# A change to a kernel

A Trainium2 kernel in Tile. Each change is traced through the code before it is run; then its result is given, and at the end why.

## The inputs

From the reference program:

~~~python
D_MODEL = 1024
BATCH = 1
SEQ = 256
DEPTH = 2
BRANCH_WIDTH = 512
N_BRANCHES = 3
SWA_Q_HEADS = 8
SWA_KV_HEADS = 2
SWA_GROUP = SWA_Q_HEADS // SWA_KV_HEADS
SWA_HEAD_DIM = BRANCH_WIDTH // SWA_Q_HEADS
WINDOW = 128
N_BUCKETS = 32
MAX_DISTANCE = 128
CONV_CHANNELS = BRANCH_WIDTH
CONV_WIDTH = 31
MLA_HEADS = 8
MLA_Q_RANK = 256
MLA_KV_RANK = 128
MLA_NOPE_DIM = 64
MLA_ROPE_DIM = 32
MLA_V_DIM = BRANCH_WIDTH // MLA_HEADS
ROPE_THETA = 10000.0
Q_BLOCK = 128
D_FF = 4 * D_MODEL
EPS = 1e-6
NEG_INF = -1e30
IN_SPLIT_SIZES = (
    SWA_Q_HEADS * SWA_HEAD_DIM,
    SWA_KV_HEADS * SWA_HEAD_DIM,
    SWA_KV_HEADS * SWA_HEAD_DIM,
    2 * CONV_CHANNELS,
    MLA_Q_RANK,
    MLA_KV_RANK,
    MLA_ROPE_DIM,
    N_BRANCHES * D_MODEL,
)
IN_COLS = sum(IN_SPLIT_SIZES)
IN_SPLIT_POINTS = tuple(sum(IN_SPLIT_SIZES[: i + 1]) for i in range(len(IN_SPLIT_SIZES) - 1))
kernel_name = "hybrid_swa_conformer_mla_gated_block"
_drawn_inputs = setup_inputs
def setup_inputs(seed: int = 0) -> dict:
    key = jax.random.key(seed)
    ks = jax.random.split(key, 20)
    f32 = jnp.float32
    def nrm(k, shape, scale):
        return jax.random.normal(k, shape, f32) * scale
    def gain(k, shape):
        return 1.0 + 0.05 * jax.random.normal(k, shape, f32)
    return {
        "x": nrm(ks[0], (BATCH, SEQ, D_MODEL), 1.0),
        "positions": jnp.broadcast_to(jnp.arange(SEQ, dtype=jnp.int32), (BATCH, SEQ)),
        "rel_bias": nrm(ks[1], (N_BUCKETS, SWA_Q_HEADS), 0.5),
        "g_final": gain(ks[2], (D_MODEL,)),
        "g_mix": gain(ks[3], (DEPTH, D_MODEL)),
        "w_in": nrm(ks[4], (DEPTH, D_MODEL, IN_COLS), D_MODEL ** -0.5),
        "swa_sinks": nrm(ks[5], (DEPTH, SWA_Q_HEADS), 0.5),
        "g_q_norm": gain(ks[6], (DEPTH, MLA_Q_RANK)),
        "w_q_up": nrm(ks[7], (DEPTH, MLA_Q_RANK, MLA_HEADS * (MLA_NOPE_DIM + MLA_ROPE_DIM)), MLA_Q_RANK ** -0.5),
        "g_kv_norm": gain(ks[8], (DEPTH, MLA_KV_RANK)),
        "w_kv_up": nrm(ks[9], (DEPTH, MLA_KV_RANK, MLA_HEADS * (MLA_NOPE_DIM + MLA_V_DIM)), MLA_KV_RANK ** -0.5),
        "w_dw": nrm(ks[10], (DEPTH, CONV_WIDTH, 1, CONV_CHANNELS), CONV_WIDTH ** -0.5),
        "b_dw": nrm(ks[11], (DEPTH, CONV_CHANNELS), 0.02),
        "g_conv_ln": gain(ks[12], (DEPTH, CONV_CHANNELS)),
        "b_conv_ln": nrm(ks[13], (DEPTH, CONV_CHANNELS), 0.02),
        "w_branch": nrm(ks[14], (DEPTH, N_BRANCHES, BRANCH_WIDTH, D_MODEL), BRANCH_WIDTH ** -0.5),
        "w_out": nrm(ks[15], (DEPTH, D_MODEL, D_MODEL), D_MODEL ** -0.5),
        "g_mlp": gain(ks[16], (DEPTH, D_MODEL)),
        "w_up": nrm(ks[17], (DEPTH, D_MODEL, D_FF), D_MODEL ** -0.5),
        "w_down": nrm(ks[18], (DEPTH, D_FF, D_MODEL), D_FF ** -0.5),
    }
def setup_inputs(seed=0):
    import zlib
    import numpy as np
    out = dict(_drawn_inputs(seed))
    spreads = {}
    factors = {'swa_sinks': 7.841, 'g_q_norm': 8.0, 'g_kv_norm': 5.112, 'b_dw': 3.004, 'b_conv_ln': 6.497}
    for name, (base, spread) in spreads.items():
        noise = np.random.default_rng([zlib.crc32(name.encode()), seed]).standard_normal(out[name].shape)
        drawn = base * np.exp(spread * noise) if base else spread * noise
        out[name] = __import__('jax').numpy.asarray(drawn.astype(out[name].dtype))
    for name, factor in factors.items():
        out[name] = (out[name] * factor).astype(out[name].dtype)
    return out
~~~

## The kernel

This version passes the check below. Parts that the changes do not touch are left out, as marked.

~~~python
import heapq
from contextlib import ExitStack, contextmanager
import numpy as np
import concourse.bacc as bacc
import concourse.bass as bass
import concourse.tile as tile
from concourse import mybir
from concourse._compat import with_exitstack
F32 = mybir.dt.float32
F32R = mybir.dt.float32r
BF16 = mybir.dt.bfloat16
I32 = mybir.dt.int32
AF = mybir.ActivationFunctionType
ALU = mybir.AluOpType
AX = mybir.AxisListType
PSUM = bass.MemoryType.PSUM
P = 128
DEPTH, S, D, DFF = 2, 256, 1024, 4096
EPS = 1e-6
NEG = -1e30
QA, KA, UB, GB, CQ, CKV, GATE = 0, 512, 768, 1280, 1792, 2048, 2208
GMIX, GMLP, BDW, GLN, BLN, GQ, GKV, NVEC = 0, 8, 16, 20, 24, 28, 30, 31
C_ID, C_FOLD, C_MASK, C_BLK, C_FREQ, C_TURN, C_SIGN, C_MID, C_HALF, NCONST = (
    0, 128, 256, 512, 544, 545, 546, 547, 548, 549)
LAST = 4
START, WINDOW, WINDOW_COLUMNS = 0.55, 3.4133, 3150.0
SCALE_C = float(96 ** -0.5)
SLOTS = {
# ... lines 29 to 33 left out
SPLIT = {
# ... lines 35 to 37 left out
EVAC = {
# ... lines 39 to 41 left out
PLACE = {
# ... lines 43 to 45 left out
K = {"bias": 10, "dist": -4, "small": 5, "rope": -17}
# ... lines 47 to 50 left out
PATIENCE = {"PE": 0.0, "ACT": 0.001, "DVE": 0.006, "POOL": 0.0, "DMA": 0.0}
FLOOR = {"rope": 12.0, "dist": 20.0}
# ... lines 53 to 72 left out
    lo, hi = np.array(first)[b], np.array(last)[b]
# ... lines 74 to 76 left out
class View:
    __slots__ = ("tile", "ap", "chain")
    def __init__(self, t, ap, chain=()):
        self.tile, self.ap, self.chain = t, ap, chain
    def _via(self, name, *args, **kw):
        return View(self.tile, getattr(self.ap, name)(*args, **kw), self.chain + ((name, args, kw),))
    def __getitem__(self, index):
        return self._via("__getitem__", index)
    def rearrange(self, pattern, **kw):
        return self._via("rearrange", pattern, **kw)
    def unsqueeze(self, axis):
        return self._via("unsqueeze", axis)
    def to_broadcast(self, shape):
        return self._via("to_broadcast", shape)
    def bitcast(self, dtype):
        return self._via("bitcast", dtype)
    @property
    def shape(self):
        return self.ap.shape
    @property
    def dtype(self):
        return self.ap.dtype
    def free_size(self):
        return self.ap.free_size()
    def box(self):
        size = mybir.dt.size(self.ap.dtype)
# ... lines 103 to 105 left out
        run, steps = 1, []
# ... lines 107 to 119 left out
    def real(self):
        a = self.tile.place()
        for name, args, kw in self.chain:
            a = getattr(a, name)(*args, **kw)
        return a
class VTile:
    def __init__(self, plan, shape, dtype, name, tag, pool, real=None):
        self.plan, self.shape, self.dtype, self.name, self.tag, self.pool, self.got = plan, shape, dtype, name, tag, pool, real
        self.row_bytes = int(np.prod(shape[1:])) * mybir.dt.size(dtype)
        self.psum = pool == "psum"
        self.log, self.left, self.held, self.seq = [], 0, real is not None, None
    def place(self):
        if self.got is None:
            bufs = SLOTS["sm"] if self.pool == "small" else SLOTS[self.tag]
            self.got = self.plan.pools[self.pool].tile(self.shape, self.dtype, name=self.name, tag=self.tag, bufs=bufs)
        return self.got
class Key:
    __slots__ = ("pos", "terms")
    def __init__(self, pos, **terms):
        self.pos, self.terms = float(pos), terms
    def __add__(self, n):
        return Key(self.pos + n, **self.terms)
    def value(self):
        return self.pos + sum(f * K[name] for name, f in self.terms.items())
class Op:
    __slots__ = ("engine", "key", "rank", "calls", "cost", "columns", "dma", "floor", "after", "next", "wait", "ready", "tiles",
                 "first", "end")
LATENCY = {
# ... lines 148 to 153 left out
class Plan:
    def __init__(self, tc, pools):
        self.tc, self.pools = tc, pools
        self.ops, self.key, self.joined, self.names, self.floor = [], Key(0), None, 0, 0.0
        self.shapes = bacc.Bacc("TRN2", target_bir_lowering=False, num_devices=1)
    def tile(self, shape, dtype, name, tag=None, pool="sbuf", real=None):
        self.names += 1
        t = VTile(self, shape, dtype, name, tag or name, pool, real)
        return View(t, self.shapes.dram_tensor(f"v{self.names}", shape, dtype, kind="Internal").ap())
    @contextmanager
    def at(self, key):
        old, self.key = self.key, key if isinstance(key, Key) else Key(key)
        yield
        self.key = old
    @contextmanager
    def not_before(self, us):
        self.floor = us
        yield
        self.floor = 0.0
    @contextmanager
    def together(self):
        self.joined = []
        yield
        self.joined = None
    def add(self, engine, call, cost, reads, writes, columns=0.0):
# ... lines 179 to 212 left out
    def place(self):
# ... lines 214 to 231 left out
        order = []
        while True:
            best = None
            for e, ops in avail.items():
                now, mine = clock[e], None
                for op in ops:
                    t = max(op.ready, now)
                    taken = {}
                    for v in op.tiles:
                        if not v.held:
                            slots = free.setdefault((v.pool, v.tag), [0.0] * (SLOTS["sm"] if v.pool == "small" else SLOTS[v.tag]))
                            n = taken.get((v.pool, v.tag), 0)
                            taken[v.pool, v.tag] = n + 1
                            if n >= len(slots) or v.seq != turn.get((v.pool, v.tag), 0) + n:
                                break
                            t = max(t, heapq.nsmallest(n + 1, slots)[n])
                    else:
                        c = (t + PATIENCE[e] * op.rank, op.rank, rank[op], t)
                        if mine is None or c < mine[0]:
# ... lines 251 to 258 left out
            for v in op.tiles:
                if not v.held:
                    heapq.heappop(free[v.pool, v.tag])
                    turn[v.pool, v.tag] = v.seq + 1
                    v.held = True
            end = t + op.cost
            if op.engine == "PE":
# ... lines 266 to 275 left out
            for v in op.tiles:
                v.left -= 1
                if not v.left and v.got is None:
                    heapq.heappush(free[v.pool, v.tag], end + (2.0 if op.dma else 0.25 if v.psum else 0.15))
            for n in op.next:
                n.ready = max(n.ready, end + n.after[op])
                n.wait -= 1
                if not n.wait:
                    avail[n.engine].append(n)
        assert len(order) == len(self.ops), (len(order), len(self.ops))
        self.order, self.estimate = order, max(clock.values())
        with self.tc.manual_schedule():
            for op in order:
                for call in op.calls:
                    call()
class Engine:
    def __init__(self, plan, name, engine):
        self.plan, self.name, self.engine = plan, name, engine
    def __getattr__(self, op):
        fn = getattr(self.engine, op)
        def call(*args, **kw):
            if op == "activation":
                kw.update(zip(("out", "in_", "func"), args))
            elif op == "memset":
                kw.update(zip(("out", "value"), args))
            writes = [v for k, v in kw.items() if k in ("out", "accum_out") and isinstance(v, View)]
            reads = [v for k, v in kw.items() if k not in ("out", "accum_out") and isinstance(v, View)]
            def issue():
                real = {k: v.real() if isinstance(v, View) else v for k, v in kw.items()}
                if op == "memset":
                    return fn(real["out"], real["value"])
                return fn(**real)
            self.plan.add(self.name, issue, getattr(self, "cost_" + self.name.lower())(op, kw), reads, writes,
                          self.columns(op, kw) if self.name == "PE" else 0.0)
        return call
    @staticmethod
    def columns(op, kw):
        w = kw["in_"] if op == "transpose" else kw["lhsT"]
        passes = 2 if op == "transpose" else 4 if w.dtype == F32 else 1
        return kw["out"].free_size() * (w.shape[0] / P) ** 2 * kw["out"].shape[0] / P * passes
    @staticmethod
    def cost_pe(op, kw):
        n = kw["out"].free_size()
        if op == "transpose":
            return 2 * n / 2400 + 0.002
        passes = 4 if kw["lhsT"].dtype == F32 else 1
        if passes == 4 and n <= 2:
            return 0.21
        if kw["lhsT"].free_size() == 64:
            return 0.14 if passes == 4 else 0.08
        return passes * max(n, 55) / 2400 + 0.003
    @staticmethod
    def cost_dve(op, kw):
        src = kw.get("in_", kw.get("in0"))
        n = (src if op == "tensor_reduce" else kw["out"]).free_size()
        if op in ("tensor_copy", "tensor_scalar") and src.tile.psum is False:
            n /= 2 if mybir.dt.size(src.dtype) == 4 else 4
        pointers = sum(isinstance(kw.get(k), View) for k in ("scalar", "scalar1", "scalar2"))
        return n / 960 + 0.068 + 0.061 * pointers
    @staticmethod
    def cost_act(op, kw):
        n = kw["out"].free_size()
        pointers = sum(isinstance(kw.get(k), View) for k in ("scale", "bias", "accum_out"))
        if n == 1 and kw.get("func") in (AF.Sin, AF.Exp):
            return 1.38
        return n / 1200 + (0.052 if kw["in_"].tile.psum else 0.093) + 0.093 * pointers
    @staticmethod
    def cost_pool(op, kw):
        n = kw["out"].free_size()
        if kw.get("op") == ALU.pow:
            return 0.23 + 0.2 * n
        return n * 2.1 / 960 + 0.1
    @staticmethod
    def cost_dma(op, kw):
        v = kw["out"] if isinstance(kw["out"], View) else kw["in_"]
        return max(v.free_size() * v.shape[0] * mybir.dt.size(v.dtype) / (352e3 if v.shape[0] == P else 230e3), 0.5)
@with_exitstack
def trunk(ctx: ExitStack, tc: tile.TileContext, A, out):
    nc = tc.nc
    const = ctx.enter_context(tc.tile_pool(name="const", bufs=1))
    pools = {
        "sbuf": ctx.enter_context(tc.tile_pool(name="sbuf", bufs=1)),
        "small": ctx.enter_context(tc.tile_pool(name="small", bufs=4)),
        "psum": ctx.enter_context(tc.tile_pool(name="psum", bufs=1, space=PSUM)),
    }
    scratch = ctx.enter_context(tc.tile_pool(name="scratch", bufs=1, space=bass.MemoryType.DRAM))
    plan = Plan(tc, pools)
    T, V, SC = Engine(plan, "PE", nc.tensor), Engine(plan, "DVE", nc.vector), Engine(plan, "ACT", nc.scalar)
    G, Q = Engine(plan, "POOL", nc.gpsimd), Engine(plan, "DMA", nc.sync)
    def keep(shape, dtype, name):
        return plan.tile(shape, dtype, name, real=const.tile(shape, dtype, name=name))
    def slab(dt, name, tag):
        return plan.tile([P, 4, 256], dt, name, tag)
    def two_parts():
        return plan.tile([P, 4, 2, S], F32R, "xp", "x")
    def row(name):
        return plan.tile([P, S], F32, name, "row")
    def tiny(n, name):
        return plan.tile([P, n], F32, name, pool="small")
    def bank(tag):
        return plan.tile([P, 512], F32, "bank_" + tag, tag, "psum")
    def bc(v, n, axis=1):
        a = v.unsqueeze(axis)
        shape = list(a.shape)
        shape[axis] = n
        return a.to_broadcast(shape)
    plan.key = Key(-50)
    cst = keep([P, NCONST], F32, "cst")
    x2 = keep([P, 2, D], F32, "x2")
    x = [x2[:, t, :] for t in range(2)]
    xin = A["x"].rearrange("o (t p) d -> p (o t) d", p=P)
    def load_x(c):
        Q.dma_start(out=x2[:, :, c * 256:(c + 1) * 256], in_=xin[:, :, c * 256:(c + 1) * 256])
    load_x(0)
    Q.dma_start(out=cst[:, C_ID:C_ID + P], in_=A["consts"][:, C_ID:C_ID + P])
    vec = keep([P, DEPTH * NVEC], F32, "vec")
    Q.dma_start(out=vec, in_=A["vecs"])
    for c in range(1, 4):
        plan.key = Key(-20.5 + c)
        load_x(c)
    plan.key = Key(-18.5, small=1)
    posb = keep([P, S], I32, "posb")
    Q.dma_start(out=posb, in_=A["positions"].broadcast_to([P, S]))
    Q.dma_start(out=cst[:, P:], in_=A["consts"][:, P:])
    posc = keep([P, 2], I32, "posc")
    Q.dma_start(out=posc, in_=A["positions"].rearrange("o (t p) -> p (o t)", p=P))
    relb = keep([P, 8], F32, "relb")
    for k in range(4):
        Q.dma_start(out=relb[32 * k:32 * (k + 1)], in_=A["rel_bias"])
    wdw = keep([P, DEPTH, 4, 31], F32, "wdw")
    Q.dma_start(out=wdw, in_=A["w_dw"])
    sink = keep([P, DEPTH * 8], F32, "sink")
    Q.dma_start(out=sink, in_=A["swa_sinks"].rearrange("(o l) h -> o (l h)", o=1).broadcast_to([P, DEPTH * 8]))
    plan.key = Key(-45)
    ident = cst[:, C_ID:C_ID + P]
    mask_pd = cst[:, C_MASK:C_MASK + 2 * P]
    identb = keep([P, P], BF16, "identb")
    maskb = keep([P, P], BF16, "maskb")
    ones = keep([P, 1], F32, "ones")
    mhalf = keep([P, 2], F32, "mhalf")
    warm = keep([P, 1], F32, "warm")
    warmb = keep([P, P], BF16, "warmb")
    V.memset(warmb, 0.0)
    def warm_up(n):
        bk = bank("mm")
        for _ in range(n):
            T.matmul(out=bk, lhsT=warmb, rhs=bc(warmb, 4), start=True, stop=True)
    warm_up(7)
    G.memset(warm, 0.0)
    SC.activation(warm, warm, AF.Sin)
    G.memset(mhalf, -0.5)
    G.memset(ones, 1.0)
    part = keep([P, P], F32, "part")
    G.memset(part, 1.0 / 512)
    plan.key = Key(-20)
    V.tensor_copy(out=identb, in_=ident)
    V.tensor_copy(out=maskb, in_=mask_pd[:, P:])
    nsink = keep([P, DEPTH * 8], F32, "nsink")
    G.tensor_scalar(out=nsink, in0=sink, scalar1=-1.0, scalar2=None, op0=ALU.mult)
    hvec = keep([P, DEPTH * NVEC], F32, "hvec")
    G.tensor_scalar(out=hvec, in0=vec, scalar1=0.5, scalar2=None, op0=ALU.mult)
    u = keep([P, 4, 30 + S], F32, "u")
    G.memset(u[:, :, 0:30], 0.0)
    turn = keep([P, S], F32, "turn")
    trig = keep([P, S], F32, "trig")
    biasT = keep([P, 8, 384], F32, "biasT")
    def pv(l, col):
        return vec[:, l * NVEC + col:l * NVEC + col + 1]
    def hv(l, col):
        return hvec[:, l * NVEC + col:l * NVEC + col + 1]
    def rope_table():
        work = slab(F32, "rope", "v")
        turns, ang, kh = work[:, 0, :], work[:, 1, :], work[:, 2, :]
        V.tensor_copy(out=ang, in_=posb)
        V.tensor_scalar(out=ang, in0=ang, scalar1=cst[:, C_FREQ:C_FREQ + 1], scalar2=None, op0=ALU.mult)
        V.tensor_scalar(out=turns, in0=ang, scalar1=1.0 / (2 * np.pi), scalar2=cst[:, C_TURN:C_TURN + 1],
                        op0=ALU.mult, op1=ALU.add)
        magic = 1.5 * 2.0 ** 23
        V.tensor_scalar(out=turns, in0=turns, scalar1=magic, scalar2=None, op0=ALU.add)
        V.tensor_scalar(out=turns, in0=turns, scalar1=-magic, scalar2=None, op0=ALU.add)
        V.tensor_scalar(out=kh, in0=turns, scalar1=magic * 2048, scalar2=None, op0=ALU.add)
        V.tensor_scalar(out=kh, in0=kh, scalar1=-magic * 2048, scalar2=None, op0=ALU.add)
        V.tensor_tensor(out=turns, in0=turns, in1=kh, op=ALU.subtract)
        two_pi = 2 * np.pi
        c1 = 6.28125
        c2 = np.round((two_pi - c1) * 2.0 ** 20) / 2.0 ** 20
        c3 = two_pi - c1 - c2
        for cc in (c1, c2, c3):
            for k in (kh, turns):
                V.scalar_tensor_tensor(out=ang, in0=k, scalar=-float(cc), in1=ang, op0=ALU.mult, op1=ALU.add)
        quarter = tiny(1, "quarter")
        V.tensor_scalar(out=quarter, in0=cst[:, C_TURN:C_TURN + 1], scalar1=float(two_pi), scalar2=None, op0=ALU.mult)
        V.tensor_scalar(out=ang, in0=ang, scalar1=quarter, scalar2=3.1415925, op0=ALU.add, op1=ALU.min)
        V.tensor_scalar(out=ang, in0=ang, scalar1=-3.1415925, scalar2=None, op0=ALU.max)
        SC.activation(ang, ang, AF.Sin)
        SC.activation(warm, ang[:, 0:1], AF.Exp)
        V.tensor_scalar(out=turn, in0=ang, scalar1=cst[:, C_SIGN:C_SIGN + 1], scalar2=None, op0=ALU.mult)
        V.tensor_copy(out=trig[64:128], in_=turn[64:128])
        V.memset(trig[0:64], 1.0)
    spreads = []
    def distances():
        n = plan.tile([P, 384], BF16, "dist_qk", "row")
        for kb in range(2):
            w = S - kb * P
            diff = plan.tile([P, w], I32, "diff", "row")
            G.tensor_tensor(out=diff, in0=posb[:, kb * P:], in1=posc[:, kb:kb + 1].to_broadcast([P, w]), op=ALU.subtract)
            V.tensor_scalar(out=n[:, 256 * kb:256 * kb + w], in0=diff, scalar1=0.0, scalar2=255.0, op0=ALU.max, op1=ALU.min)
        upper = plan.tile([P, P], BF16, "upper", "row")
        V.scalar_tensor_tensor(out=upper, in0=mask_pd[:, 0:P], scalar=-1.0, in1=ident, op0=ALU.is_ge, op1=ALU.max)
        V.tensor_tensor(out=n[:, 0:P], in0=n[:, 0:P], in1=n[:, P:2 * P], op=ALU.subtract)
        V.tensor_tensor(out=n[:, 0:P], in0=n[:, 0:P], in1=upper, op=ALU.mult)
        V.tensor_tensor(out=n[:, 0:P], in0=n[:, 0:P], in1=n[:, P:2 * P], op=ALU.add)
        far = plan.tile([P, S], BF16, "far", real=scratch.tile([P, S], BF16, name="far"))
        for kb in range(2):
            Q.dma_start(out=far[:, kb * P:(kb + 1) * P], in_=n[:, 256 * kb:256 * kb + P])
        mid, half = cst[:, C_MID:C_MID + 1], cst[:, C_HALF:C_HALF + 1]
        for kb in range(2):
            for g0 in (0, 16):
# ... lines 494 to 502 left out
    def bias_table():
        rb = []
        rest = relb
        for i in range(3):
            piece = plan.tile([P, 8], BF16, f"rbp{i}", pool="small")
# ... lines 508 to 512 left out
            blk = plan.tile([P, 4, 8], BF16, f"rbb{i}", pool="small")
# ... lines 514 to 516 left out
        for kb in range(2):
            for g0 in range(0, 32, 4):
# ... lines 519 to 526 left out
                if g0 % 16 == 12:
                    k0 = (g0 // 16) * 64
                    for base, own in (((0, 1), (P, 0)), ((2 * P, 1),))[kb]:
                        V.tensor_tensor(
                            out=biasT[:, :, base + k0:base + k0 + 64].rearrange("p h k -> p k h"),
                            in0=acc.rearrange("p (k h) -> p k h", h=8),
                            in1=bc(mask_pd[:, own * P + k0:own * P + k0 + 64], 8, 2), op=ALU.add)
    loads = []
    def plain(src, r0, rows, c0, cols):
        def load(dst):
            Q.dma_start(out=dst.rearrange("p (k c) -> p k c", c=cols),
                        in_=src[r0:r0 + rows, c0:c0 + cols].rearrange("(k p) c -> p k c", p=P))
        return load
    def two_columns(src, k, c0, c1):
        def load(dst):
            d = dst.rearrange("p (k j c) -> p k j c", k=2, j=2)
            w = src[k * 256:(k + 1) * 256, c0:2 * c1 - c0].rearrange("(k p) (j c) -> p k j c", p=P, j=2)[:, :, :, 0:256]
            for kk in range(2):
                Q.dma_start(out=d[:, kk], in_=w[:, kk])
        return load
    def swa_queries(src, k):
        def load(dst):
            d = dst.rearrange("p (k j h c) -> p k j h c", k=2, j=4, h=2)
            with plan.together():
                for h in range(2):
                    for kk in range(2):
                        Q.dma_start(out=d[:, kk, :, h, :], in_=src[(2 * k + kk) * P:(2 * k + kk + 1) * P, h * 256:(h + 1) * 256]
                                    .rearrange("p (j c) -> p j c", j=4))
        return load
    def low_rank_kv(src, k):
        def load(dst):
            d = dst.rearrange("p (k c) -> p k c", c=256)
            with plan.together():
                for o, c0, n in ((0, 0, 160), (160, 144, 16), (176, 128, 16)):
                    Q.dma_start(out=d[:, :, o:o + n],
                                in_=src[k * 512:(k + 1) * 512, CKV + c0:CKV + c0 + n].rearrange("(k p) c -> p k c", p=P))
        return load
    def query_up(src, k):
        def load(dst):
            d = dst.rearrange("p (h c) -> p h c", c=P)
            w = src[k * P:(k + 1) * P, :].rearrange("p (h c) -> p h c", c=96)
            with plan.together():
                for o, c0, n in ((0, 0, 96), (96, 80, 16), (112, 64, 16)):
                    Q.dma_start(out=d[:, :, o:o + n], in_=w[:, :, c0:c0 + n])
        return load
    def keys_values_up(src):
        def load(dst):
            with plan.together():
                for i in range(2):
                    Q.dma_start(out=dst[:, i * 512:(i + 1) * 512].rearrange("p (h c) -> p h c", c=64),
                                in_=src.rearrange("p (h c) -> p h c", c=P)[:, :, i * 64:(i + 1) * 64])
        return load
# ... lines 579 to 594 left out
        for f in range(8):
            loads += [plain(A["w_up"][l], k * 256, 256, f * 512, 512) for k in range(4)]
        for c in range(2):
            loads += [plain(A["w_down"][l], k * 256, 256, c * 512, 512) for k in range(16)]
    used, section = [0], [""]
    def begin(name, l):
        section[0] = f"{name}{l}"
    def chunk(rotary=False):
        i = used[0]
        used[0] += 1
        with plan.at(i - 20.0):
            raw = plan.tile([P, 1024], F32, "raw")
            loads[i](raw)
        with plan.at(Key(i, **{"split_" + section[0]: -1}) if i else Key(-12)):
            hi, lo = plan.tile([P, 1024], F32R, "whi"), plan.tile([P, 1024], F32R, "wlo")
            cuts = () if rotary else ((0, 512), (512, 1024)) if i == 0 else ((0, 1024),)
            for c0, c1 in cuts:
                a, b, c = (v[:, c0:c1] for v in (raw, hi, lo))
                if i == 0:
                    V.tensor_copy(out=b, in_=a)
                else:
                    SC.copy(out=b, in_=a)
                V.tensor_tensor(out=c, in0=a, in1=b, op=ALU.subtract)
            if rotary:
                a, b, c = (v.rearrange("p (k c) -> p k c", c=256) for v in (raw, hi, lo))
                SC.copy(out=b[:, :, 0:192], in_=a[:, :, 0:192])
                V.tensor_tensor(out=c[:, :, 0:P], in0=a[:, :, 0:P], in1=b[:, :, 0:P], op=ALU.subtract)
                V.tensor_tensor(out=b[:, :, 192:256], in0=a[:, :, P:192], in1=b[:, :, P:192], op=ALU.subtract)
        plan.key = Key(i)
        return hi, lo
    @contextmanager
    def evacuation():
        with plan.at(Key(used[0] - 1, **{"evac_" + section[0]: -1})):
            yield
    def halves(v):
        return v.rearrange("p (i s) -> p i s", s=S)
    def mm3(o, lh, ll, rh, rl, start, stop):
        with plan.together():
            T.matmul(out=o, lhsT=lh, rhs=rh, start=start, stop=False)
            T.matmul(out=o, lhsT=lh, rhs=rl, start=False, stop=False)
            T.matmul(out=o, lhsT=ll, rhs=rh, start=False, stop=stop)
    def split_out(src, hi, lo, scale=None):
        if scale is None:
            SC.copy(out=hi, in_=src)
            V.tensor_tensor(out=lo, in0=src, in1=hi, op=ALU.subtract)
        else:
            SC.activation(hi, src, AF.Copy, scale=scale)
            V.scalar_tensor_tensor(out=lo, in0=src, scalar=scale, in1=hi.bitcast(F32), op0=ALU.mult, op1=ALU.subtract)
    def feature_major(xh, xl):
        banks = [bank("mm"), bank("mm")]
        for k in range(4):
            hi, lo = chunk()
            for ct in range(4):
                o = banks[ct // 2][:, (ct % 2) * 256:(ct % 2 + 1) * 256]
                for kk in range(2):
                    kt = 2 * k + kk
                    cs = slice(kk * 512 + ct * P, kk * 512 + (ct + 1) * P)
                    mm3(o, hi[:, cs], lo[:, cs], xh[kt // 4][:, kt % 4, :], xl[kt // 4][:, kt % 4, :],
                        kt == 0 and ct % 2 == 0, kt == 7 and ct % 2 == 1)
        return banks
    def feature_pairs(xp):
        banks = [bank(t) for t in ("mm", "mm", "ps", "ps")]
        for k in range(4):
            hi, lo = chunk()
            for ct in range(4):
                for kk in range(2):
                    kt = 2 * k + kk
                    cs = slice(kk * 512 + ct * P, kk * 512 + (ct + 1) * P)
                    both = xp[kt // 4][:, kt % 4, :, :]
                    with plan.together():
                        T.matmul(out=banks[ct], lhsT=hi[:, cs], rhs=both.rearrange("p a s -> p (a s)"), start=kt == 0, stop=False)
                        T.matmul(out=banks[ct][:, 0:S], lhsT=lo[:, cs], rhs=both[:, 0, :], start=False, stop=kt == 7)
        return banks
    def token_major(banks, nchunk, kt0, ah, al, first, last):
        for k in range(nchunk):
            hi, lo = chunk()
            for t in range(2):
                for kk in range(2):
                    kt = kt0 + 2 * k + kk
                    ts = slice(t * P, (t + 1) * P)
                    cs = slice(kk * 512, (kk + 1) * 512)
                    mm3(banks[t], ah[kt // 4][:, kt % 4, ts], al[kt // 4][:, kt % 4, ts], hi[:, cs], lo[:, cs],
                        first and k == 0 and kk == 0, last and k == nchunk - 1 and kk == 1)
    def squares(c, ss, *ts):
        for t in ts or range(2):
            junk = plan.tile([P, 512], BF16, "junk")
            SC.activation(junk, x[t][:, c * 512:(c + 1) * 512], AF.Square, accum_out=ss[:, 2 * t + c:2 * t + c + 1])
    def norm_half(l, gcol, c, xp, ss):
        xh, xl = xp[:, :, 0, :], xp[:, :, 1, :]
        for pair in range(2):
            ps = bank(("ps", "yb")[pair])
            for kk in range(2):
                kt = c * 4 + pair * 2 + kk
                for t in range(2):
                    T.transpose(out=ps[:, kk * 256 + t * P:kk * 256 + (t + 1) * P], in_=x[t][:, kt * P:(kt + 1) * P],
                                identity=ident)
            for kk in range(2):
                kt = c * 4 + pair * 2 + kk
                split_out(ps[:, kk * 256:(kk + 1) * 256], xh[:, kt % 4, :], xl[:, kt % 4, :], pv(l, gcol + kt))
        with plan.at(plan.key + 2):
            squares(c, ss)
    def norm_stats(ss):
        s3 = ss.rearrange("p (t c) -> p t c", c=2)
        s2 = tiny(2, "s2")
        G.tensor_tensor(out=s2, in0=s3[:, :, 0], in1=s3[:, :, 1], op=ALU.add)
        G.tensor_scalar(out=s2, in0=s2, scalar1=1.0 / D, scalar2=EPS, op0=ALU.mult, op1=ALU.add)
        r = tiny(2, "rstd")
        G.tensor_tensor(out=r, in0=s2, in1=mhalf, op=ALU.pow)
        return r
    def across(o, r):
        for t in range(2):
            T.transpose(out=o[:, t * P:(t + 1) * P], in_=r[:, t:t + 1].to_broadcast([P, P]), identity=ident)
    def attend(scores_of, v_of, soft, yh, yl, name, l, st):
        for qb in range(2):
            L = (qb + 1) * P
            nh = 512 // L
            y = bank("yb")
            for g in range(8 // nh):
                heads = list(range(g * nh, (g + 1) * nh))
                f = (2 * qb + g) / 5
                plan.key = Key(st["base"], **{f"{name}_{l}": 1 - f, f"{name}_end{l}": f})
                ps = bank("ps")
                with plan.together():
                    scores_of(ps, qb, heads)
                p = soft(ps, qb, heads)
                tp = bank("tp")
                blocks = [p[:, h * L + kb * P:h * L + (kb + 1) * P] for kb in range(qb + 1) for h in range(nh)]
                with plan.together():
                    for i, v in enumerate(blocks):
                        T.transpose(out=tp[:, i * P:(i + 1) * P], in_=v, identity=ident)
                pT = plan.tile([P, 512], F32, "pT")
                SC.copy(out=pT, in_=tp)
                with plan.together():
                    for i, h in enumerate(heads):
                        for kb in range(qb + 1):
                            b = kb * nh + i
                            half = 64 * (h % 2)
                            T.matmul(out=y[half:half + 64, (h // 2) * P:(h // 2 + 1) * P], lhsT=v_of(kb, h),
                                     rhs=pT[:, b * P:(b + 1) * P], start=(kb == 0), stop=(kb == qb))
            qs = slice(qb * P, (qb + 1) * P)
            split_out(y.rearrange("p (c q) -> p c q", q=P), yh[:, :, qs], yl[:, :, qs])
    def normalize(p3, den, heads):
        rinv = tiny(len(heads), "rinv")
        V.reciprocal(out=rinv, in_=den)
        for i in range(len(heads)):
            SC.activation(p3[:, i, :], p3[:, i, :], AF.Copy, scale=rinv[:, i:i + 1])
    def swa(l, st):
# ... lines 742 to 744 left out
        def scores(ps, qb, heads):
            L = (qb + 1) * P
            for i, h in enumerate(heads):
                pr = slice(64 * (h // 4), 64 * (h // 4) + 64)
                T.matmul(out=ps[:, i * L:(i + 1) * L], lhsT=qT[pr, h % 4, qb * P:(qb + 1) * P], rhs=kT[pr, 0:L],
                         start=True, stop=True)
        def soft(ps, qb, heads):
            L = (qb + 1) * P
            h0, h1 = heads[0], heads[-1] + 1
            sinks = slice(l * 8 + h0, l * 8 + h1)
            p = plan.tile([P, 512], F32, "p")
# ... lines 756 to 770 left out
    def mla(l, st):
# ... lines 772 to 776 left out
        V.tensor_copy(out=r4.rearrange("p (a b) -> p a b", b=2), in_=bc(st["rstd"], 2))
        V.tensor_tensor(out=s4, in0=ssq[:, 0:4], in1=r4, op=ALU.mult)
        V.tensor_tensor(out=s4, in0=s4, in1=r4, op=ALU.mult)
# ... lines 780 to 783 left out
        V.tensor_tensor(out=rc, in0=s4, in1=r4, op=ALU.mult)
# ... lines 785 to 789 left out
        V.tensor_tensor(out=ctab, in0=ps[:, 0:256], in1=trig, op=ALU.mult)
        kvn = st["kvn"]
        V.tensor_tensor(out=kvn, in0=ps[:, 256:512], in1=kvn, op=ALU.mult)
# ... lines 793 to 796 left out
        T.matmul(out=ps[:, 0:256], lhsT=cst[:, C_FOLD:C_FOLD + P], rhs=st["kpe"], start=True, stop=True)
# ... lines 798 to 803 left out
        plan.key = Key(st["base"], **{f"up_{l}": 1})
# ... lines 805 to 814 left out
        plan.key = Key(st["base"], **{f"up_{l}": 1})
# ... lines 816 to 831 left out
        def scores(ps, qb, heads):
            L = (qb + 1) * P
            for i, h in enumerate(heads):
                T.matmul(out=ps[:, i * L:(i + 1) * L], lhsT=qT[h // 4][:, h % 4, qb * P:(qb + 1) * P],
                         rhs=kT[h // 4][:, h % 4, 0:L], start=(i == 0), stop=False)
            T.matmul(out=ps.rearrange("p (h k) -> p h k", k=L)[:, :, qb * P:(qb + 1) * P], lhsT=identb,
                     rhs=bc(maskb, len(heads)), start=False, stop=True)
        def soft(ps, qb, heads):
            L = (qb + 1) * P
# ... lines 841 to 845 left out
            p = plan.tile([P, 512], F32, "p")
# ... lines 847 to 852 left out
    def conv(l, st, base):
        acc = slab(F32, "acc", "v")
        for pair in range(2):
# ... lines 856 to 866 left out
        plan.key = Key(base, **{f"ln_{l}": 1})
        def pairs(v):
            s2 = plan.tile([P, 512], F32, "pairs", "p")
            V.tensor_tensor(out=halves(s2), in0=v[:, 0:2, :], in1=v[:, 2:4, :], op=ALU.add)
            return halves(s2)
# ... lines 872 to 876 left out
        V.tensor_tensor(out=acc, in0=acc, in1=bc(ps[:, 0:S], 4), op=ALU.subtract)
        sq = slab(F32, "sq", "c")
# ... lines 879 to 886 left out
        V.tensor_scalar(out=va, in0=ps[:, 0:2], scalar1=1.0 / 512, scalar2=EPS, op0=ALU.mult, op1=ALU.add)
        G.tensor_tensor(out=va, in0=va, in1=mhalf, op=ALU.pow)
        ps = bank("ps")
        across(ps[:, 0:256], va)
        V.tensor_tensor(out=acc, in0=acc, in1=bc(ps[:, 0:S], 4), op=ALU.mult)
# ... lines 892 to 900 left out
    with plan.at(Key(0, rope=1)), plan.not_before(FLOOR["rope"]):
        rope_table()
    with plan.at(Key(0, dist=1)), plan.not_before(FLOOR["dist"]):
        distances()
    ss = tiny(4, "ss")
    xg = [two_parts() for _ in range(2)]
    for c in range(2):
        plan.key = Key(-10 + c)
# ... lines 909 to 911 left out
    for l in range(DEPTH):
        base = float(used[0])
        plan.key = Key(base - 4)
        xh, xl = [a[:, :, 0, :] for a in xg], [a[:, :, 1, :] for a in xg]
        rstd = norm_stats(ss)
        rstdh, rs8 = tiny(2, "rstdh"), tiny(2, "rs8")
        G.tensor_scalar(out=rstdh, in0=rstd, scalar1=0.5, scalar2=None, op0=ALU.mult)
        G.tensor_scalar(out=rs8, in0=rstd, scalar1=0.125, scalar2=None, op0=ALU.mult)
# ... lines 920 to 923 left out
        SC.copy(out=rb, in_=ps[:, 0:256])
        SC.activation(rbh, ps[:, 0:256], AF.Copy, scale=0.5)
        begin("glu", l)
        for g in range(2):
            bk = feature_major(xh, xl)
            with evacuation():
                gate, a = plan.tile([P, 512], F32, "p"), plan.tile([P, 512], F32, "pT")
# ... lines 931 to 948 left out
        plan.key = Key(st["base"], **{f"a_{l}": 1})
# ... lines 950 to 964 left out
        plan.key = Key(st["base"], **{f"a_{l}": 1})
# ... lines 966 to 985 left out
        plan.key = Key(st["base"], **{f"up_{l}": 1})
# ... lines 987 to 990 left out
        for c in range(2):
            for n in range(3):
                bk = [bank("mm"), bank("mm")]
                token_major(bk, 4, 0, xh, xl, True, True)
                with evacuation():
                    gt = slab(F32, "gate", "g").rearrange("p a b -> p (a b)").rearrange("p (t c) -> p t c", t=2)
# ... lines 997 to 1002 left out
        for n, c in [(n, c) for n in (0, 2, 1) for c in range(2)]:
            bk = [bank("mm"), bank("mm")]
            yh, yl = st["y"][n]
            token_major(bk, 2, 0, [yh], [yl], True, True)
            with evacuation():
                gt = gates[n, c]
# ... lines 1009 to 1017 left out
                for pair in range(2):
                    ps = bank(("ps", "yb")[pair])
                    for kk in range(2):
                        k = pair * 2 + kk
                        for t in range(2):
                            T.transpose(out=ps[:, kk * 256 + t * P:kk * 256 + (t + 1) * P],
                                        in_=totals[c][:, t, k * P:(k + 1) * P], identity=ident)
                    split_out(halves(ps), mh[:, 2 * pair:2 * pair + 2, :], ml[:, 2 * pair:2 * pair + 2, :], 0.5)
                mT.append((mh, ml))
        mh, ml = [a for a, _ in mT], [b for _, b in mT]
        begin("out", l)
        ss = tiny(4, "ss")
        xg = []
        for c in range(2):
            bk = [bank("mm"), bank("mm")]
            token_major(bk, 4, 0, mh, ml, True, True)
            with evacuation():
                for t in range(2):
                    xs = x[t][:, c * 512:(c + 1) * 512]
                    V.tensor_tensor(out=xs, in0=bk[t], in1=xs, op=ALU.add)
                xg.append(two_parts())
                norm_half(l, GMLP, c, xg[c], ss)
        rstd = norm_stats(ss)
        rstd2 = tiny(2, "rstd2")
        G.tensor_tensor(out=rstd2, in0=rstd, in1=rstd, op=ALU.mult)
        begin("mu", l)
        hh, hl = [], []
        for f in range(8):
            bk = feature_pairs(xg)
            with evacuation():
                fh, fl = (slab(F32R, n, "ggygyaaa"[f]) for n in ("fh", "fl"))
                for i in range(2):
                    rel = plan.tile([P, 512], F32, "rel", "p")
                    rest = plan.tile([P, 512], F32, "rest", "pT")
                    for j in range(2):
                        js = slice(j * S, (j + 1) * S)
                        SC.copy(out=rest[:, js], in_=bk[2 * i + j][:, S:])
                        V.tensor_tensor(out=rel[:, js], in0=bk[2 * i + j][:, 0:S], in1=rest[:, js], op=ALU.add)
                    V.scalar_tensor_tensor(out=rel, in0=rel, scalar=0.0, in1=rel, op0=ALU.max, op1=ALU.mult)
                    split_out(halves(rel), fh[:, 2 * i:2 * i + 2, :], fl[:, 2 * i:2 * i + 2, :])
            hh.append(fh)
            hl.append(fl)
        begin("md", l)
        ss = tiny(4, "ss")
        xg = []
        for c in range(2):
            if c == 1 and l == DEPTH - 1:
                break
            bk = [bank("mm"), bank("mm")]
            token_major(bk, 16, 0, hh, hl, True, True)
            with evacuation():
                for t in range(2):
                    xs = x[t][:, c * 512:(c + 1) * 512]
                    V.scalar_tensor_tensor(out=xs, in0=bk[t], scalar=rstd2[:, t:t + 1], in1=xs, op0=ALU.mult, op1=ALU.add)
                if l + 1 < DEPTH:
                    xg.append(two_parts())
                    norm_half(l + 1, GMIX, c, xg[c], ss)
    ov = out.rearrange("o (t p) d -> t (o p) d", p=P)
    gf = plan.tile([P, D], F32, "gf", "x")
    with evacuation():
        Q.dma_start(out=gf, in_=A["g_final"].rearrange("(o d) -> o d", o=1).broadcast_to([P, D]))
        pre = []
        for t in range(2):
            squares(0, ss, t)
            p = tiny(1, f"pre{t}")
            V.tensor_scalar(out=p, in0=ss[:, 2 * t:2 * t + 1], scalar1=1.0 / D, scalar2=EPS, op0=ALU.mult, op1=ALU.add)
            V.tensor_tensor(out=x[t][:, 0:512], in0=x[t][:, 0:512], in1=gf[:, 0:512], op=ALU.mult)
            pre.append(p)
    parts = [(0, 0, 512), (1, 0, 256), (1, 256, 512)]
    bk = [bank("mm") for _ in parts]
    def last(k, part):
        hi, lo = w[k]
        t, c0, c1 = part
        for kk in range(2):
            kt = 2 * k + kk
            ts = slice(t * P, (t + 1) * P)
            cs = slice(kk * 512 + c0, kk * 512 + c1)
            mm3(bk[parts.index(part)][:, 0:c1 - c0], hh[kt // 4][:, kt % 4, ts], hl[kt // 4][:, kt % 4, ts], hi[:, cs], lo[:, cs],
                kt == 0, kt == 31)
    w = {}
    for k in range(16 - LAST):
        w[k] = chunk()
        for part in parts:
            last(k, part)
    for k in range(16 - LAST, 16):
        w[k] = chunk()
    for i, part in enumerate(parts):
        t, c0, c1 = part
        plan.key = Key(used[0] - 1)
        for k in range(16 - LAST, 16):
            last(k, part)
        xs = x[t][:, 512 + c0:512 + c1]
        V.scalar_tensor_tensor(out=xs, in0=bk[i][:, 0:c1 - c0], scalar=rstd2[:, t:t + 1], in1=xs, op0=ALU.mult, op1=ALU.add)
        junk = plan.tile([P, 512], BF16, "junk")
        sq = tiny(1, f"sq{i}")
        SC.activation(junk[:, 0:c1 - c0], xs, AF.Square, accum_out=sq)
        p = tiny(1, f"sum{i}")
        V.tensor_scalar(out=p, in0=sq, scalar1=1.0 / D, scalar2=pre[t], op0=ALU.mult, op1=ALU.add)
        pre[t] = p
        if c1 == 512:
            rstd = tiny(1, f"rstd{t}")
            G.tensor_tensor(out=rstd, in0=p, in1=mhalf[:, 0:1], op=ALU.pow)
            for j in range(2):
                xs = x[t][:, 512 + 256 * j:768 + 256 * j]
                V.scalar_tensor_tensor(out=xs, in0=xs, scalar=rstd, in1=gf[:, 512 + 256 * j:768 + 256 * j], op0=ALU.mult,
                                       op1=ALU.mult)
                xs = x[t][:, 256 * j:256 * (j + 1)]
                SC.activation(xs, xs, AF.Copy, scale=rstd)
            for j in (2, 0, 3, 1):
                Q.dma_start(out=ov[t][:, 256 * j:256 * (j + 1)], in_=x[t][:, 256 * j:256 * (j + 1)])
    plan.place()
    return plan
def arrange(inputs):
    a = {k: np.ascontiguousarray(inputs[k]) for k in (
        "x", "positions", "rel_bias", "g_final", "w_in", "swa_sinks", "w_q_up", "w_kv_up", "w_branch", "w_out",
        "w_up", "w_down")}
    cols = []
    for l in range(DEPTH):
        for k in ("g_mix", "g_mlp", "b_dw", "g_conv_ln", "b_conv_ln", "g_q_norm", "g_kv_norm"):
            cols.append(np.asarray(inputs[k])[l].reshape(-1, P).T)
    a["vecs"] = np.ascontiguousarray(np.concatenate(cols, axis=1))
    w = np.asarray(inputs["w_dw"])[:, :, 0, :].reshape(DEPTH, 31, 4, P)
    a["w_dw"] = np.ascontiguousarray(w.transpose(3, 0, 2, 1))
    a["consts"] = shape_constants()
    return a
def kernel(**inputs):
    from concourse.bass_utils import run_bass_kernel_spmd
    arrays = arrange(inputs)
    nc = bacc.Bacc("TRN2", target_bir_lowering=False, num_devices=1)
    aps = {k: nc.dram_tensor(f"in_{k}", a.shape, mybir.dt.from_np(a.dtype), kind="ExternalInput").ap()
           for k, a in arrays.items()}
    out = nc.dram_tensor("out", (1, S, D), F32, kind="ExternalOutput").ap()
    with tile.TileContext(nc) as tc:
        trunk(tc, aps, out)
    r = run_bass_kernel_spmd(nc, [{f"in_{k}": a for k, a in arrays.items()}], core_ids=[0])
    return r.results[0]["out"]
~~~

## The check

Each version is built for the chip and then run in the instruction-level simulator with its race detector on. The run must end, and the outputs must be finite and agree with the reference within bounds. A version can fail by a data race, a semaphore race, a deadlock, NaN or inf, wrong values, a read of memory that it has not written, or a refusal by the build. The simulator fills memory that was never written with NaN and refuses most reads of bytes that still belong to an earlier tile. Tile gives a tile its slot at its first write; tiles of one tag take their slots in the order in which the code first writes them, while other ready work may be reordered; a deadlock over slots is found when the kernel is built. The race detector takes semaphore waits and drains, with what follows from them, as order. Queue order serves between TensorE's matmuls and transposes, except in the row-tile case below; on another engine it does not order a compute instruction's write after an earlier compute instruction's read, whatever the distance. It also counts as data races, when nothing orders them, two engines on one PSUM bank and 32-partition quadrant, reads included; two matmuls from different row tiles of one tiling mode into one bank and quadrant; and two Pool instructions in which different Q7 cores both read or both write the same 16 partitions, the cores being counted from each operand's start partition. A wait on an engine's compute instruction covers its earlier compute instructions. Most reads of SBUF or PSUM bytes last written under another tensor's name are refused, padding included.

## Change 1, to the kernel above

~~~diff
--- before.py
+++ after.py
@@ -318,6 +318,8 @@
         n = kw["out"].free_size()
         if op == "transpose":
             return 2 * n / 2400 + 0.002
+        if kw["lhsT"].dtype == F32R:
+            return max(n / 2400 + 0.0133, 0.112)
         passes = 4 if kw["lhsT"].dtype == F32 else 1
         if passes == 4 and n <= 2:
             return 0.21
@@ -343,12 +345,12 @@
     def cost_pool(op, kw):
         n = kw["out"].free_size()
         if kw.get("op") == ALU.pow:
-            return 0.23 + 0.2 * n
-        return n * 2.1 / 960 + 0.1
+            return 0.33 + 0.22 * n
+        return 0.1 if op == "memset" else max(n * 2.1 / 960 + 0.1, 0.27)
     @staticmethod
     def cost_dma(op, kw):
         v = kw["out"] if isinstance(kw["out"], View) else kw["in_"]
-        return max(v.free_size() * v.shape[0] * mybir.dt.size(v.dtype) / (352e3 if v.shape[0] == P else 230e3), 0.5)
+        return max(v.free_size() * v.shape[0] * mybir.dt.size(v.dtype) / (290e3 if v.shape[0] == P else 230e3), 0.5)
 @with_exitstack
 def trunk(ctx: ExitStack, tc: tile.TileContext, A, out):
     nc = tc.nc
@@ -362,6 +364,7 @@
     plan = Plan(tc, pools)
     T, V, SC = Engine(plan, "PE", nc.tensor), Engine(plan, "DVE", nc.vector), Engine(plan, "ACT", nc.scalar)
     G, Q = Engine(plan, "POOL", nc.gpsimd), Engine(plan, "DMA", nc.sync)
+    QA2 = Engine(plan, "DMA", nc.scalar)
     def keep(shape, dtype, name):
         return plan.tile(shape, dtype, name, real=const.tile(shape, dtype, name=name))
     def slab(dt, name, tag):
@@ -385,11 +388,10 @@
     x = [x2[:, t, :] for t in range(2)]
     xin = A["x"].rearrange("o (t p) d -> p (o t) d", p=P)
     def load_x(c):
-        Q.dma_start(out=x2[:, :, c * 256:(c + 1) * 256], in_=xin[:, :, c * 256:(c + 1) * 256])
+        (QA2 if c == 1 else Q).dma_start(out=x2[:, :, c * 256:(c + 1) * 256], in_=xin[:, :, c * 256:(c + 1) * 256])
     load_x(0)
-    Q.dma_start(out=cst[:, C_ID:C_ID + P], in_=A["consts"][:, C_ID:C_ID + P])
     vec = keep([P, DEPTH * NVEC], F32, "vec")
-    Q.dma_start(out=vec, in_=A["vecs"])
+    QA2.dma_start(out=vec, in_=A["vecs"])
     for c in range(1, 4):
         plan.key = Key(-20.5 + c)
         load_x(c)
@@ -407,7 +409,9 @@
     sink = keep([P, DEPTH * 8], F32, "sink")
     Q.dma_start(out=sink, in_=A["swa_sinks"].rearrange("(o l) h -> o (l h)", o=1).broadcast_to([P, DEPTH * 8]))
     plan.key = Key(-45)
-    ident = cst[:, C_ID:C_ID + P]
+    ident = keep([P, P], F32, "ident")
+    G.memset(ident, 0.0)
+    G.affine_select(out=ident, in_=ident, compare_op=ALU.not_equal, fill=1.0, base=0, pattern=[[-1, P]], channel_multiplier=1)
     mask_pd = cst[:, C_MASK:C_MASK + 2 * P]
     identb = keep([P, P], BF16, "identb")
     maskb = keep([P, P], BF16, "maskb")
@@ -610,10 +614,7 @@
             cuts = () if rotary else ((0, 512), (512, 1024)) if i == 0 else ((0, 1024),)
             for c0, c1 in cuts:
                 a, b, c = (v[:, c0:c1] for v in (raw, hi, lo))
-                if i == 0:
-                    V.tensor_copy(out=b, in_=a)
-                else:
-                    SC.copy(out=b, in_=a)
+                SC.copy(out=b, in_=a)
                 V.tensor_tensor(out=c, in0=a, in1=b, op=ALU.subtract)
             if rotary:
                 a, b, c = (v.rearrange("p (k c) -> p k c", c=256) for v in (raw, hi, lo))
@@ -656,14 +657,19 @@
         banks = [bank(t) for t in ("mm", "mm", "ps", "ps")]
         for k in range(4):
             hi, lo = chunk()
-            for ct in range(4):
-                for kk in range(2):
-                    kt = 2 * k + kk
-                    cs = slice(kk * 512 + ct * P, kk * 512 + (ct + 1) * P)
-                    both = xp[kt // 4][:, kt % 4, :, :]
-                    with plan.together():
-                        T.matmul(out=banks[ct], lhsT=hi[:, cs], rhs=both.rearrange("p a s -> p (a s)"), start=kt == 0, stop=False)
-                        T.matmul(out=banks[ct][:, 0:S], lhsT=lo[:, cs], rhs=both[:, 0, :], start=False, stop=kt == 7)
+            cts = [(ct,) for ct in range(4)] if k == 3 else [range(4)]
+            for some in cts:
+                for short in (False, True):
+                    for ct in some:
+                        for kk in range(2):
+                            kt = 2 * k + kk
+                            cs = slice(kk * 512 + ct * P, kk * 512 + (ct + 1) * P)
+                            both = xp[kt // 4][:, kt % 4, :, :]
+                            if short:
+                                T.matmul(out=banks[ct][:, 0:S], lhsT=lo[:, cs], rhs=both[:, 0, :], start=False, stop=kt == 7)
+                            else:
+                                T.matmul(out=banks[ct], lhsT=hi[:, cs], rhs=both.rearrange("p a s -> p (a s)"), start=kt == 0,
+                                         stop=False)
         return banks
     def token_major(banks, nchunk, kt0, ah, al, first, last):
         for k in range(nchunk):
@@ -1076,11 +1082,12 @@
     gf = plan.tile([P, D], F32, "gf", "x")
     with evacuation():
         Q.dma_start(out=gf, in_=A["g_final"].rearrange("(o d) -> o d", o=1).broadcast_to([P, D]))
+        G.tensor_scalar(out=gf, in0=gf, scalar1=float(D ** 0.5), scalar2=None, op0=ALU.mult)
         pre = []
         for t in range(2):
             squares(0, ss, t)
             p = tiny(1, f"pre{t}")
-            V.tensor_scalar(out=p, in0=ss[:, 2 * t:2 * t + 1], scalar1=1.0 / D, scalar2=EPS, op0=ALU.mult, op1=ALU.add)
+            V.tensor_scalar(out=p, in0=ss[:, 2 * t:2 * t + 1], scalar1=D * EPS, scalar2=None, op0=ALU.add)
             V.tensor_tensor(out=x[t][:, 0:512], in0=x[t][:, 0:512], in1=gf[:, 0:512], op=ALU.mult)
             pre.append(p)
     parts = [(0, 0, 512), (1, 0, 256), (1, 256, 512)]
@@ -1111,20 +1118,21 @@
         junk = plan.tile([P, 512], BF16, "junk")
         sq = tiny(1, f"sq{i}")
         SC.activation(junk[:, 0:c1 - c0], xs, AF.Square, accum_out=sq)
-        p = tiny(1, f"sum{i}")
-        V.tensor_scalar(out=p, in0=sq, scalar1=1.0 / D, scalar2=pre[t], op0=ALU.mult, op1=ALU.add)
-        pre[t] = p
-        if c1 == 512:
+        if c1 < 512:
+            p = tiny(1, f"sum{i}")
+            V.tensor_tensor(out=p, in0=sq, in1=pre[t], op=ALU.add)
+            pre[t] = p
+        else:
             rstd = tiny(1, f"rstd{t}")
-            G.tensor_tensor(out=rstd, in0=p, in1=mhalf[:, 0:1], op=ALU.pow)
+            G.tensor_scalar(out=rstd, in0=sq, scalar1=pre[t], scalar2=-0.5, op0=ALU.add, op1=ALU.pow)
             for j in range(2):
                 xs = x[t][:, 512 + 256 * j:768 + 256 * j]
                 V.scalar_tensor_tensor(out=xs, in0=xs, scalar=rstd, in1=gf[:, 512 + 256 * j:768 + 256 * j], op0=ALU.mult,
                                        op1=ALU.mult)
                 xs = x[t][:, 256 * j:256 * (j + 1)]
                 SC.activation(xs, xs, AF.Copy, scale=rstd)
-            for j in (2, 0, 3, 1):
-                Q.dma_start(out=ov[t][:, 256 * j:256 * (j + 1)], in_=x[t][:, 256 * j:256 * (j + 1)])
+            for j, q in ((2, Q), (0, Q), (3, Q), (1, QA2)):
+                q.dma_start(out=ov[t][:, 256 * j:256 * (j + 1)], in_=x[t][:, 256 * j:256 * (j + 1)])
     plan.place()
     return plan
 def arrange(inputs):
~~~

### Trace

1. Hunks in order.
 - `cost_pe`, `cost_pool` and `cost_dma` change model costs only.
 - `QA2` adds a planner engine "DMA" on `nc.scalar`; `load_x(1)`, the `vec` load and one store per `t` use it.
 - The load of `cst[:, 0:128]` goes.
 - `ident` becomes a kept tile [128,128] F32, built by a Pool memset and `affine_select`.
 - The split of chunk 0 moves from DVE to ACT.
 - `feature_pairs` loses `together` and regroups long and short matmuls over banks mm, mm, ps, ps.
 - `gf` (tag "x") is scaled on Pool. `pre`, `sum{i}` and `rstd{t}` (small pool) get a new formula with a Pool add-and-pow.

2. Costs. They feed `end = t + op.cost` and so the order. `kw["lhsT"].dtype == F32R` sits after the transpose return, so every reaching op has `lhsT`. In `cost_pool`, `op == "memset"` compares the method name. For the new tensor_scalar, `kw.get("op")` is None, giving 0.27. Can a new order break correctness? An op enters `avail` only when `n.wait` reaches 0, and slots go by `v.seq != turn.get(...)`. The emitted list is therefore topological under the planner's edges, and Tile adds its semaphores from the accesses in that order. A greedy slot stall would trip `assert len(order) == len(self.ops)`; the slot counts and the edge builder in `add` are left out, so this cannot be replayed. It remains a small risk.

3. DMA on the ACT queue. The `Engine` wrapper passes `dma_start` with `out` and `in_`; the DRAM side is not a View, and a View is resolved by `real()`. `load_x(1)` writes `x2[:, :, 256:512]`, which overlaps no other load. A plain copy issued from ACT is HWDGE. The Trainium skill says that DMAs from one queue are not FIFO in completion; do readers rely on queue order? They do not: each reader of `x2` or `vec` is traced by Tile, which supplies a completion wait. These loads need no earlier result, so ACT is not held behind a consumer.

4. Identity. With p the partition and j the column, `affine_select` evaluates 0 + 1·p − 1·j. Where this is not equal to 0 it keeps the 0.0 of the memset; at p = j it writes 1.0. Row 0 gets column 0, row 64 column 64, row 127 column 127. The memset writes every byte under the name `ident` before the in-place read. Both Pool instructions start at partition 0, so Q7 core k serves partitions 16k to 16k+15 in each, and no core reads another's output. Both operands are SBUF.

5. Is any `cst` column in 0:128 still read? Printed readers use `ident`, or columns from 128 up (`C_FOLD` 128, `C_MASK` 256, `C_FREQ` 544 and so on), and `cst[:, P:]` loads 128 to 548. `identb`, `upper`, `across`, `norm_half` and `attend` take the rebound `ident`, whose writers have key -45. The left-out parts of `bias_table` and `mla` cannot be read for a direct C_ID use. In the printed lines nothing reads the columns that lost their load.

6. Space: 128·4 = 512 bytes more per partition. The slot table is left out, so no total can be formed; growth is small.

7. Chunk 0. The two cuts 0:512 and 512:1024 write `hi` by `SC.copy` into F32R, and DVE subtracts `hi` from `raw` into `lo`. The same operand types serve chunks i > 0. The bytes covered are the full 1024 columns, and the cross-engine edge from ACT to DVE comes from Tile.

8. `feature_pairs`, k = 0: `cts = [range(4)]`. Long matmuls run ct 0 with kt 0 (start, all 512 columns) and kt 1, then ct 1, 2, 3; next the short ones add `lo·xh` into columns 0:256 of each bank. k = 1 has kt 2, 3 and no start. k = 3 runs per ct: long kt 6, 7, then short kt 6, 7, the last with stop. Each bank still has 8 long and 8 short products, the same set as before. The only `first_mm` is the first matmul into that bank, so it clears bits before any partial sum exists. `range(4)` is re-iterable, so both values of `short` see all four ct.

9. Could the freed short matmuls overtake the start? Their boxes overlap the long output in columns 0:256; `feature_major` and the old version also emitted successive accumulating ops on one bank as separate planner ops, needing the same write-after-write edges. `add` is left out, so the edge code itself is unseen.

10. Could evacuation collide? `SC.copy(out=rest[:, js], in_=bk[2 * i + j][:, S:])` reads columns 256:512, last written by long kt 7, while the short kt 6, 7 now stand as separate ops on columns 0:256 of the same bank. If the planner compares boxes alone, the copy could be emitted between them. Tile orders any two engines' accesses to one bank within a tensor, so ACT and PE are kept apart by a wait whichever is emitted first. The upper columns get no further product after long kt 7, but the group's stop comes only with short kt 7, so a copy emitted between them would read inside the open group. DVE's `in0=bk[...][:, 0:S]` overlaps the short outputs and follows the last.

11. Chunk operands: `hi` is released after its eight long matmuls and `lo` after its eight short ones. `left` counts accesses per tile, so reuse waits for the last reader.

12. Final norm. Reference factor: (sum/1024 + EPS)^-0.5 · g = 32·(sum + 1024·EPS)^-0.5 · g. `gf` is multiplied by 32 before its DVE reads; `pre` = ss + D·EPS. For t = 0, part (0,0,512) goes straight to the else branch: rstd = (sq + pre[0])^-0.5. For t = 1, part (1,0,256) makes `p` = sq + pre[1], and part (1,256,512) adds its sq. All four 256-column groups enter once. The first half was multiplied by the scaled `gf` after its squares, then by rstd, so both halves carry 32·g·rstd.

13. New Pool operands. `scalar1=pre[t]` is a [P,1] SBUF F32 tile, `scalar2=-0.5` an immediate, and ops add then pow; Pool pow already ran through tensor_tensor. The Trainium skill does not list this exact pair for Pool, which leaves a slight legality risk. `gf` is SBUF and written in full by its DMA before the in-place scale. `sq` and `pre` have writers (ACT accumulator, DVE) first.

14. Stores: j order 2, 0, 3, 1; j = 1 on ACT reads `x[t][:, 256:512]` after the `SC.activation` that writes it. Issue order on ACT would not be enough, but Tile waits on the completion. The four output ranges are disjoint.

15. Weighing: no printed line gives a certain fault. The riskiest new access is the ACT read of `bk[...][:, S:]` beside short matmuls on that bank; Tile's same-bank serialisation keeps the two engines apart there. Residual risks are a slot stall from the new order and the Pool add/pow form. The forecast is that the version should pass.

Verdict before the run: it passes the check (chance of passing: 82 in 100).

### Result

The version was refused by the build.

~~~text
AssertionError: tensor_scalar on nc.gpsimd: op0=add and op1=pow must each be one of bypass, add, subtract, mult, max, min, is_equal, is_gt, is_ge, is_le, is_lt, the Pool engine's TENSOR_SCALAR op set (neuron-cc: NCC_IXCG966 "Instruction engine check failed (Pool)"; a bit-vector op pair is a Vector-engine-only form there, NCC_IBIR766). not_equal and the bit-vector ops run on nc.vector.tensor_scalar; divide, pow, mod and abs_max on neither engine's tensor_scalar
  line 1159, in kernel: trunk(tc, aps, out)
  line 1136, in trunk: plan.place()
  line 290, in place: call()
  line 307, in issue: return fn(**real)
~~~

## Trying a fix

Step 13 left the Pool add/pow form as a legality risk. The message settles it: `op0=add` is in Pool's TENSOR_SCALAR set, `op1=pow` is not. The repair must form `sq + pre[t]` and its -0.5 power separately, through `tensor_tensor`, which already takes `ALU.pow` with `mhalf` on Pool.

~~~diff
--- before.py
+++ after.py
@@ -1125,5 +1125,6 @@
         else:
             rstd = tiny(1, f"rstd{t}")
-            G.tensor_scalar(out=rstd, in0=sq, scalar1=pre[t], scalar2=-0.5, op0=ALU.add, op1=ALU.pow)
+            G.tensor_tensor(out=rstd, in0=sq, in1=pre[t], op=ALU.add)
+            G.tensor_tensor(out=rstd, in0=rstd, in1=mhalf[:, 0:1], op=ALU.pow)
             for j in range(2):
                 xs = x[t][:, 512 + 256 * j:768 + 256 * j]
~~~

Both forms are already used on Pool in `norm_stats`, and the value remains (sq + pre[t])^-0.5. The in-place second step stays on the same partitions and needs no new tile. One more Pool operation slightly alters the planned order. The chief risk is a fault hidden until now, since the build stopped while issuing: the regrouped `feature_pairs`, a left-out reader of the unloaded `cst` columns, or the ACT-queue loads. Those look sound, so a pass is likely. Chance of passing: 84 in 100.

The patched version passed the check.

The run confirms that the sum and the power, taken apart on Pool, build and agree with the reference; the patched version was not run on a chip. The patch cures the fault. It gives up only the fused Pool instruction and keeps the rest of the change, with the last sum still on Pool. The other hunks ran only together, so none is proven alone. The plan said that both parts must go through `tensor_tensor`. That was too strict: by the message only the power had to leave `tensor_scalar`, whose set has `add`. No other printed line needs the same mend.

## Why change 1 failed

The deciding rule comes from the message: an ALU op must be in the op set of the instruction that carries it, and Pool's `tensor_scalar` lacks the power on either op slot. The message bars `pow` from the Vector engine's `tensor_scalar` as well, so moving the fused line to DVE would not have mended it. Before the change these lines were protected because the power was taken by `G.tensor_tensor` with `mhalf`. The planner's slot assertion stands before the loop that issues the calls, so it had already held.

On a chip. The build refuses this version, so no program exists and nothing reaches a chip.

The trace in hindsight. Step 13 went wrong. It reached the right line, then supported it with "Pool pow already ran through tensor_tensor" and left "a slight legality risk". That carries a permission from one instruction to another. What was assumed without checking is that an ALU op legal in Pool `tensor_tensor` is legal in Pool `tensor_scalar`.

The printed kernel gave a hint: every Pool `tensor_scalar` printed in full before the change uses `mult` or `add` only, while each printed `pow` goes through `G.tensor_tensor` with `mhalf`, a tile filled with -0.5. That contrast does not prove the rule, which the message supplies, but it marked the new form as untried in this kernel.

Step 15 then listed the form as residual beside a slot stall. Its statement that no printed line gives a certain fault was false, because the line of step 13 did. The slot worry of step 2 did not come about: the traceback stands past the assertion. The formula of step 12 holds for the patched version, which keeps it.

To carry over. When a change puts an ALU op into another instruction or onto another engine, check each op against the set of that instruction on that engine: `pow` working in Pool `tensor_tensor` does not make it legal in `tensor_scalar`, on Pool or on the Vector engine.
